# A change to a kernel

A Trainium2 kernel in Tile for eight cores. Each change is traced through the code before it is run; then its result is given, and at the end why.

## The inputs

From the reference program:

~~~python
D_MODEL = 1024
BATCH = 1
SEQ = 256
DEPTH = 1
MEM_LEN = 256
EPS = 1e-6
NEG_INF = -1e30
BIG = 1e30
GLA_HEADS = 4
GLA_DK = 64
GLA_DV = 128
GLA_RANK = 16
GLA_TAU = 16.0
GLA_CHUNK = 64
NSA_HEADS = 8
NSA_KV_GROUPS = 2
NSA_HPG = NSA_HEADS // NSA_KV_GROUPS
NSA_DH = 64
CMP_BLOCK = 32
CMP_STRIDE = 16
CMP_HIDDEN = 128
SLC_BLOCK = 64
SLC_TOPK = 16
WINDOW = 512
Q_BLOCK = 128
REL_BUCKETS = 32
REL_MAX_DIST = 2048
XA_HEADS = 4
XA_DH = D_MODEL // XA_HEADS
PEER_HEADS = 8
PEER_NKEYS = 128
PEER_EXPERTS = PEER_NKEYS * PEER_NKEYS
PEER_TOPK = 16
PEER_DKEY = 128
PEER_TOKEN_CHUNK = 128
IN_SIZES = (GLA_HEADS * GLA_DK, GLA_HEADS * GLA_DK, GLA_HEADS * GLA_DV, GLA_HEADS * GLA_DV, GLA_RANK,
            NSA_HEADS * NSA_DH,
            NSA_KV_GROUPS * NSA_DH, NSA_KV_GROUPS * NSA_DH,
            NSA_KV_GROUPS * NSA_DH, NSA_KV_GROUPS * NSA_DH,
            NSA_KV_GROUPS * NSA_DH, NSA_KV_GROUPS * NSA_DH,
            NSA_HEADS * 3)
IN_COLS = sum(IN_SIZES)
~~~

The reference program's inputs, by name, type and shape, before any split over the cores:

~~~text
x: bfloat16 [1, 256, 1024]
mem: bfloat16 [1, 256, 1024]
rel_bias: bfloat16 [32, 8]
norm_mix: bfloat16 [1, 1024]
w_in: bfloat16 [1, 1024, 2856]
gla_gate_w2: bfloat16 [1, 16, 256]
gla_gate_b: bfloat16 [1, 256]
gla_out_norm: bfloat16 [1, 128]
cmp_pos_k: bfloat16 [1, 32, 64]
cmp_pos_v: bfloat16 [1, 32, 64]
cmp_k_w1: bfloat16 [1, 2048, 128]
cmp_k_w2: bfloat16 [1, 128, 64]
cmp_v_w1: bfloat16 [1, 2048, 128]
cmp_v_w2: bfloat16 [1, 128, 64]
w_out: bfloat16 [1, 1024, 1024]
norm_xattn: bfloat16 [1, 1024]
norm_mem: bfloat16 [1, 1024]
xa_wq: bfloat16 [1, 1024, 1024]
xa_wk: bfloat16 [1, 1024, 1024]
xa_wv: bfloat16 [1, 1024, 1024]
xa_wo: bfloat16 [1, 1024, 1024]
norm_ffn: bfloat16 [1, 1024]
peer_wq: bfloat16 [1, 1024, 1024]
peer_subkeys: bfloat16 [1, 8, 2, 128, 64]
peer_down: bfloat16 [1, 16384, 1024]
peer_up: bfloat16 [1, 16384, 1024]
norm_final: bfloat16 [1024]
~~~

## The kernel

This version passes the check below. Parts that the changes do not touch are left out, as marked.

~~~python
import math
import numpy as np
import concourse.bass as bass
from concourse import mybir
F32 = mybir.dt.float32
F16 = mybir.dt.float16
BF16 = mybir.dt.bfloat16
U8 = mybir.dt.uint8
U32 = mybir.dt.uint32
ALU = mybir.AluOpType
ACT = mybir.ActivationFunctionType
AX = mybir.AxisListType
# ... lines 13 to 57 left out
def kernel(tc, ins, outs, debug=None):
# ... lines 59 to 67 left out
    dma = nc.sync.dma_start
# ... lines 69 to 78 left out
    ):
        def ps(dt=F32):
            n = 512 if dt == F32 else 1024
            return psp.tile([128, n], dt, name="bank", tag="bank")
# ... lines 83 to 87 left out
        def evac(out_ap, in_ap):
            _flip[0] ^= 1
            if _flip[0]:
                nc.vector.tensor_copy(out=out_ap, in_=in_ap)
            else:
                nc.scalar.copy(out=out_ap, in_=in_ap)
        def after(inst, prior):
            tc.add_manual_dep(inst.ins, prior.ins.name,
                              mybir.DependencyInfo(mybir.DependencyClass.Sync, mybir.DependencyReason.DATA), reason="load order")
        def follow(inst, prior):
            tc.add_manual_dep(inst.ins, prior.ins.name,
                              mybir.DependencyInfo(mybir.DependencyClass.NoSync, mybir.DependencyReason.DATA), reason="engine order")
# ... lines 100 to 108 left out
        dma(out=x_sb[:, 0, :], in_=xr[:, 0, :])
# ... lines 110 to 121 left out
        id16 = ka[:, 0:256].bitcast(F16)
        idb = ka[:, 256:512].bitcast(BF16)
# ... lines 124 to 128 left out
        iota = kb[:, 0:256].bitcast(BF16)
        selm = kb[:, 256:384].bitcast(BF16)
        maskt = kb[:, 384:640]
# ... lines 132 to 151 left out
        dma(out=wt[:, :, 320:336], in_=w_in[:, :, 1536:1552])
# ... lines 153 to 162 left out
        gw2 = cst.tile([16, 64], BF16, name="gw2")
        gdma(out=gw2[:], in_=ins["gla_gate_w2"][0][:, bass.ds(ghd64, 64)])
        gb = cst.tile([64, 1], BF16, name="gb")
        gdma(out=gb[:], in_=ins["gla_gate_b"][0][bass.ds(ghd64, 64)].unsqueeze(1))
        prow = cst.tile([16, 256], BF16, name="prow")
        gdma(out=prow[0:8, :], in_=ins["cmp_pos_k"][0].rearrange("(m l) d -> m (l d)", l=4))
        gdma(out=prow[8:16, :], in_=ins["cmp_pos_v"][0].rearrange("(m l) d -> m (l d)", l=4))
        gon = cst.tile([128, 64], BF16, name="gon")
        gdma(out=gon[:], in_=ins["gla_out_norm"][0][bass.ds(gown * 64, 64)].partition_broadcast(128))
        gdma(out=kb[:], in_=t_b[:, :])
        cw2 = cst.tile([128, 2, 64], BF16, name="cw2")
        for n, nm in enumerate(("k", "v")):
            gdma(out=cw2[:, n], in_=ins[f"cmp_{nm}_w2"][0])
        xq = wk.tile([128, 256], BF16, name="xq")
        xown = ins["x"][0].rearrange("(t r p) d -> r t p d", t=2, p=16)
        for j in range(4):
            for t in range(2):
                gdma(out=xq[32 * j + 16 * t:32 * j + 16 * t + 16, :],
                     in_=xown[bass.ds(gpid, 1), t, :, 256 * j:256 * j + 256])
        gf = cst.tile([128, 256], BF16, name="gf")
        for j in range(4):
            gdma(out=gf[32 * j:32 * j + 32, :], in_=ins["norm_final"][256 * j:256 * j + 256].partition_broadcast(32))
        skn = wk.tile([128, 16, 64], BF16, name="skn")
# ... lines 186 to 192 stand in the diff
        xwq = wts.tile([128, 8, 1024], BF16, name="xwq", offset=16384)
        xwqr = ins["xa_wq"][0].rearrange("(k p) c -> p k c", p=128)
        downT = wts.tile([128, 8, 16, 128], BF16, name="downT", offset=32768)
        ups = [wts.tile([128, 8, 1024], BF16, name="up%d" % n, offset=16384 * n) for n in range(2)]
        upr = ins["peer_up"][0].rearrange("(i p) d -> p i d", p=128)
        def load_up(prior):
            for b in range(4):
                d = dma(out=ups[b // 2][:, 4 * (b % 2):4 * (b % 2) + 4], in_=upr[:, 4 * b:4 * b + 4])
                after(d, prior)
        iotax = cst.tile([128, 128, 8], BF16, name="iotax")
        nc.gpsimd.tensor_copy(out=iotax[:], in_=iota.unsqueeze(2).to_broadcast([128, 128, 8]))
        iotak = cst.tile([128, 16, 16], BF16, name="iotak")
        nc.gpsimd.tensor_copy(out=iotak[:], in_=iota16.unsqueeze(2).to_broadcast([128, 16, 16]))
        def rstd_from(ms, out_ap, scale=1.0):
            l = tmp.tile([128, 2], F32, name="lnt")
            n = ms.shape[1]
            nc.scalar.activation(l[:, 0:n], ms, ACT.Ln, bias=eps[:], scale=scale)
            nc.scalar.activation(out_ap, l[:, 0:n], ACT.Exp, scale=-0.5)
        def norm_T(src, gi, dst, interleaved=False, behind=None):
            ss = tmp.tile([128, 2], F32, name="ss2")
            junk = sh.tile([128, 1024], F32, name="junk", offset=49248)
            for t in range(2):
                sq = nc.scalar.activation(junk[:], src[:, t, :], ACT.Square, accum_out=ss[:, t:t + 1])
                if behind is not None:
                    follow(sq, behind)
            rs = tmp.tile([128, 2], F32, name="rs2")
            rstd_from(ss[:], rs[:], 1.0 / 1024)
            hn = sh.tile([128, 2, 1024], F16, name="hn", offset=53344)
            for t in range(2):
                nc.vector.tensor_scalar(out=hn[:, t], in0=src[:, t, :], scalar1=rs[:, t:t + 1], scalar2=None, op0=ALU.mult)
            for kk in range(2):
                p = ps(F16)
                for k in range(4):
                    for t in range(2):
                        c = 4 * kk + k
                        blk = hn[:, t, c:1024:8] if interleaved else hn[:, t, c * 128:c * 128 + 128]
                        nc.tensor.transpose(p[:, k * 256 + t * 128:k * 256 + t * 128 + 128], blk, id16)
                for k in range(4):
                    o = dst[:, 4 * kk + k, :]
                    i = p[:, k * 256:k * 256 + 256]
                    g = gi[:, 4 * kk + k:4 * kk + k + 1]
                    if k % 2:
                        nc.scalar.mul(o, i, g)
                    else:
                        nc.vector.tensor_scalar(out=o, in0=i, scalar1=g, scalar2=None, op0=ALU.mult)
        g0T = cst.tile([128, 8], F32, name="g0T")
        gT = cst.tile([128, 3, 8], F32, name="gT")
        pg = ps(BF16)
        nc.tensor.transpose(pg[:, 0:8], g0row[:], idb[0:8, 0:8])
        nc.vector.tensor_copy(out=g0T[:], in_=pg[:, 0:8])
        hnT = sh.tile([128, 8, 256], F16, name="hnT", offset=35136)
        norm_T(x_sb, g0T, hnT)
        pr = ps()
        nc.tensor.matmul(pr[0:1, :], lhsT=relc[:], rhs=oh[:], start=True, stop=True)
        rrow = cst.tile([1, 512], BF16, name="rrow")
        nc.scalar.copy(out=rrow[:], in_=pr[0:1, :])
        dma(out=rdram[:, :], in_=rrow[:])
        hank = cst.tile([128, 384], BF16, name="hank")
        hsrc = bass.AP(tensor=rdram[:, :].tensor, offset=0, ap=[[1, 128], [1, 384]])
        dma(out=hank[:], in_=hsrc)
        cw1 = sh.tile([128, 2, 8, 2, 128], BF16, name="cw1", offset=14656)
        for n, nm in enumerate(("k", "v")):
            dma(out=cw1[:, n], in_=ins[f"cmp_{nm}_w1"][0].rearrange("(m p t) h -> p m t h", p=128, t=2))
        mem_sb = sh.tile([128, 2, 1024], BF16, name="mem_sb", offset=31040)
        dma(out=mem_sb[:], in_=ins["mem"][0].rearrange("(t p) d -> p t d", p=128))
        wkv = sh.tile([128, 2, 8, 128], BF16, name="wkv", offset=22848)
        dma(out=wkv[:, 0], in_=ins["xa_wk"][0].rearrange("(p k) c -> p k c", k=8))
        dma(out=wkv[:, 1], in_=ins["xa_wv"][0].rearrange("(p k) c -> p k c", k=8))
# ... lines 261 to 267 stand in the diff
            pg = ps(BF16)
            nc.tensor.transpose(pg[:, 0:16], grow[:], idb[0:16, 0:16])
            for two in range(2):
                nc.tensor.transpose(pg[:, 32 + 16 * two:48 + 16 * two], prow[:, two:256:2], idb[0:16, 0:16])
            nc.vector.tensor_copy(out=gT[:, 0:2], in_=pg[:, 0:16].rearrange("p (a b) -> p a b", a=2))
            nc.gpsimd.tensor_copy(out=gT[:, 2], in_=gmem[:])
            posT = cst.tile([128, 2, 2, 8], F16, name="posT")
            nc.vector.tensor_copy(out=posT[:], in_=pg[:, 32:64].rearrange("p (a b c) -> p a b c", a=2, b=2))
            return posT
        def projT(c0, c1):
            p = ps()
# ... lines 279 to 285 left out
        nc.scalar.copy(out=kwT[:], in_=p[0:64, 0:256])
        p = projT(0, 128)
        qk = sh.tile([64, 2, 256], F32, name="qk", offset=47200)
        nc.scalar.mul(qk[:, 0, :], p[0:64, 0:256], 0.125)
        nc.vector.tensor_copy(out=qk[:, 1, :], in_=p[64:128, 0:256])
        p = ps()
        nc.tensor.matmul(p[0:64, 0:256], lhsT=gw2[:], rhs=glrT[:], start=True, stop=True)
        gbf = cst.tile([64, 1], F32, name="gbf")
        nc.vector.tensor_copy(out=gbf[:], in_=gb[:])
        az = tmp.tile([64, 256], F32, name="az", bufs=1)
        nc.scalar.activation(az[:], p[0:64, 0:256], ACT.Abs, bias=gbf[:])
        zz = wk.tile([64, 256], F32, name="zz", tag="zz")
        nc.vector.tensor_scalar(out=zz[:], in0=p[0:64, 0:256], scalar1=gbf[:], scalar2=0.0, op0=ALU.add, op1=ALU.min)
        nc.scalar.activation(az[:], az[:], ACT.Exp, scale=-1.0)
        nc.scalar.activation(az[:], az[:], ACT.Ln, bias=1.0)
        nc.vector.tensor_tensor(out=zz[:], in0=zz[:], in1=az[:], op=ALU.subtract)
        bT = wk.tile([64, 256], F32, name="bT", tag="bT")
        ones = cst.tile([64, 256], F32, name="ones")
# ... lines 304 to 310 left out
        at = wk.tile([128, 3, 128], F16, name="at")
        nc.gpsimd.memset(at[:], 0.0)
        HALF = (128, 64, 32)
        fr = tmp.tile([64, 3, 256], F32, name="fr", bufs=1)
        for n, L in enumerate(HALF):
            hv = lambda a: a.rearrange("p (b h l) -> p b h l", h=2, l=L)
# ... lines 317 to 325 left out
        for n in range(2):
            for two in range(2):
                nc.gpsimd.tensor_copy(out=win[:, n, :, two, 15:16], in_=posT[:, two, n, :].unsqueeze(2))
                for g in range(4):
                    base = p[64 * two + 32 * n:64 * two + 32 * n + 32, g:g + 1]
                    src = bass.AP(tensor=base.tensor, offset=base.offset, ap=[list(base.ap[0]), [4, 8], [16, 15]])
# ... lines 332 to 334 left out
                    else:
                        nc.scalar.copy(out=o, in_=src)
        zn = sh.tile([128, 2, 323], F32, name="zn", offset=43328)
        v16 = sh.tile([128, 2, 320], F16, name="v16", offset=45920)
        for t in range(2):
            p = ps()
            for k in range(8):
                nc.tensor.matmul(p[:, 0:323], lhsT=hnT[:, k, 128 * t:128 * t + 128], rhs=wn[:, k, :], start=(k == 0), stop=(k == 7))
            nc.scalar.copy(out=zn[:, t, :], in_=p[:, 0:323])
            nc.vector.tensor_copy(out=v16[:, t, :], in_=p[:, 0:320])
        gates = wk.tile([128, 2, 3], F32, name="gates")
        nc.scalar.activation(gates[:], zn[:, :, 320:323], ACT.Exp, scale=-1.0)
        nc.vector.tensor_scalar(out=gates[:], in0=gates[:], scalar1=1.0, scalar2=None, op0=ALU.add)
        nc.vector.reciprocal(out=gates[:], in_=gates[:])
        nc.vector.tensor_tensor(out=gates[:, 0, 0:1], in0=gates[:, 0, 0:1], in1=any31, op=ALU.mult)
        o_sb = wk.tile([128, 2, 128], F16, name="o_sb")
        kinds = ((kwT, 256, 2), (ksT, 192, 1))
        lall = wk.tile([128, 2, 3], F32, name="lall")
        pes = []
        for t in range(2):
            nk = 128 * (t + 1)
            qs = nqT[:, 128 * t:128 * t + 128]
            pS = ps()
            for n, (kT, _, _) in enumerate(kinds):
                o = pS[:, 256 * n:256 * n + nk]
                nc.tensor.matmul(o, lhsT=jb, rhs=hank[:, 128 - 128 * t:256], start=(n == 0), stop=False, skip_group_check=True)
                nc.tensor.matmul(o, lhsT=qs, rhs=kT[:, 0:nk], start=False, stop=True, skip_group_check=True)
            nm = tmp.tile([128, 2], F32, name="nm")
            nc.vector.tensor_reduce(out=nm[:], in_=pS[:].rearrange("p (a b) -> p a b", a=2)[:, :, 0:nk], axis=AX.X, op=ALU.max, negate=True)
            pe = tmp.tile([128, 2, 256], F16, name="pe")
# ... lines 365 to 440 stand in the diff
                nc.tensor.matmul(p[:, 16 * n:16 * n + 16], lhsT=cw1[:, n, m // 2, m % 2, :], rhs=win[:, n, m // 2, m % 2, :],
                                 start=(n == 0 and m == 0), stop=(m == 15), skip_group_check=True)
        ca = tmp.tile([128, 2, 16], F32, name="ca")
        nc.vector.tensor_copy(out=ca[:], in_=p[:, 0:32].rearrange("p (a b) -> p a b", a=2))
        xx = tmp.tile([128, 2, 15], F32, name="cxx")
        nc.vector.tensor_tensor(out=xx[:], in0=ca[:, :, 0:15], in1=ca[:, :, 15:16].to_broadcast([128, 2, 15]), op=ALU.add)
        u = tmp.tile([128, 2, 15], F32, name="cu")
        nc.vector.tensor_tensor(out=u[:], in0=xx[:], in1=xx[:], op=ALU.mult)
        nc.vector.tensor_scalar(out=u[:], in0=u[:], scalar1=0.044715, scalar2=1.0, op0=ALU.mult, op1=ALU.add)
        nc.vector.tensor_tensor(out=u[:], in0=u[:], in1=xx[:], op=ALU.mult)
        nc.scalar.activation(u[:], u[:], ACT.Exp, scale=-2.0 * math.sqrt(2.0 / math.pi))
        nc.vector.tensor_scalar(out=u[:], in0=u[:], scalar1=1.0, scalar2=None, op0=ALU.add)
        nc.vector.reciprocal(out=u[:], in_=u[:])
        cg = tmp.tile([128, 2, 15], F16, name="cg")
        nc.vector.tensor_tensor(out=cg[:], in0=u[:], in1=xx[:], op=ALU.mult)
        p = ps()
# ... lines 457 to 459 left out
        p = ps()
        nc.tensor.matmul(p[0:15, 0:64], lhsT=cg[:, 1], rhs=cw2[:, 1, :], start=True, stop=True)
        vcm = wk.tile([15, 64], F16, name="vcm")
        nc.scalar.copy(out=vcm[:], in_=p[0:15, 0:64])
        pC = ps()
        for t in range(2):
            c0 = 31 if t else 159
            o = pC[:, 16 * t:16 * t + 15]
            nc.tensor.matmul(o, lhsT=jb, rhs=hank[:, c0:c0 + 16 * 14 + 1:16], start=(t == 0), stop=False, skip_group_check=True)
            nc.tensor.matmul(o, lhsT=nqT[:, 128 * t:128 * t + 128], rhs=kcT[:], start=False, stop=True, skip_group_check=True)
# ... lines 470 to 472 left out
        for t in range(2):
            nc.scalar.activation(pc[:, t, 0:15], pC[:, 16 * t:16 * t + 15], ACT.Exp, bias=nmc[:, t:t + 1], accum_out=lall[:, t, 0:1])
        gl = wk.tile([128, 2, 3], F32, name="gl")
        nc.vector.reciprocal(out=gl[:], in_=lall[:])
        nc.vector.tensor_tensor(out=gl[:], in0=gl[:], in1=gates[:], op=ALU.mult)
        pT = ps(F16)
        for t in range(2):
# ... lines 480 to 485 stand in the diff
            for n, (_, vo, _) in enumerate(kinds):
                for kt in range(t + 1):
                    nc.tensor.matmul(pO[:, 64 * n:64 * n + 64], lhsT=pts[:, n, kt, :], rhs=v16[:, kt, vo:vo + 64],
                                     start=(n == 0 and kt == 0), stop=(kt == t), skip_group_check=True)
            nc.tensor.matmul(pO[:, 128:192], lhsT=ptc[:, 128 * t:128 * t + 128], rhs=vcm[:], start=False, stop=True, skip_group_check=True)
            acc = tmp.tile([128, 64], F32, name="nacc")
# ... lines 492 to 497 stand in the diff
        oT = wk.tile([128, 256], F16, name="oT")
        nc.vector.tensor_copy(out=oT[:], in_=pT[:, 0:256])
        psend = wts.tile([128, 2, 1024], F16, name="psend", offset=2048)
        for t in range(2):
            for hf in range(2):
                p = ps()
                nc.tensor.matmul(p[:], lhsT=oT[:, 128 * t:128 * t + 128], rhs=wo2[:, 512 * hf:512 * hf + 512], start=True, stop=True)
                o = psend[:, t, 512 * hf:512 * hf + 512]
                if hf:
                    ps_copy = nc.scalar.copy(out=o, in_=p[:])
                else:
                    nc.vector.tensor_copy(out=o, in_=p[:])
        kvall = wk.tile([128, 8, 512], F16, name="kvall")
        def allgather(dst, src, pat, **kw):
            with tc.collective(replica_groups=GROUPS, shared_outs=[dst], sems=1, **kw) as cc:
                inc = cc.remote_dma_broadcast_einops(dst, src, remote_sem=cc.sems[0], repeat=pat)
                cc.wait_inc(cc.sems[0], inc, acquire=[dst])
        def alltoall(dst, src, pat):
# ... lines 516 to 562 stand in the diff
        pwq_dma = dma(out=pwq[:], in_=ins["peer_wq"][0].rearrange("(k p) c -> p k c", p=128))
        def col_proj(lhs_of, w):
            p = ps()
            for k in range(8):
                for j in range(4):
                    nc.tensor.matmul(p[32 * j:32 * j + 32, 0:256], lhsT=lhs_of(k), rhs=w[:, k, 256 * j:256 * j + 256],
                                     start=(k == 0), stop=(k == 7))
            return p
        def local_rstd(h, nm):
            ss = tmp.tile([128, 1], F32, name="lss")
            jk = tmp.tile([128, 256], F32, name="ljk", bufs=1)
            nc.scalar.activation(jk[:], h[:], ACT.Square, accum_out=ss[:])
            p = ps()
            nc.tensor.matmul(p[:, 0:1], lhsT=bm, rhs=ss[:], start=True, stop=True)
            rs = tmp.tile([128, 1], F32, name="lrs")
            nc.vector.tensor_scalar(out=rs[:], in0=p[:, 0:1], scalar1=1e-6, scalar2=None, op0=ALU.add)
            nc.gpsimd.tensor_tensor(out=rs[:], in0=rs[:], in1=pw[:, 0:1], op=ALU.pow)
            return rs
        def transpose_local(src, dst, gi=None):
            p = ps(F16)
            for q in range(2):
                nc.tensor.transpose(p[:, 128 * q:128 * q + 128], src[:, 128 * q:128 * q + 128], id16)
            pv = p[:, 0:256].rearrange("p (q j t) -> p q j t", q=2, j=4)
            if gi is None:
                nc.vector.tensor_copy(out=dst[:], in_=p[:, 0:256].rearrange("p (q c) -> p q c", q=2))
            else:
                for q in range(2):
                    g = gT[:, gi, :].rearrange("p (j q) -> p q j", q=2)[:, q, :].unsqueeze(2).to_broadcast([128, 4, 32])
                    nc.vector.tensor_tensor(out=dst[:, q, :].rearrange("p (j t) -> p j t", j=4), in0=pv[:, q], in1=g, op=ALU.mult)
        def select_sum(parts):
            p = ps()
            for t in range(2):
                for j in range(4):
                    nc.tensor.matmul(p[32 * j:32 * j + 32, 0:256], lhsT=selm[:, 32 * t:32 * t + 32],
                                     rhs=parts[t][:, 256 * j:256 * j + 256], start=(t == 0), stop=(t == 1))
            return p
        p = select_sum([prec[:, 0, :], prec[:, 1, :]])
        h1f = wk.tile([128, 256], F16, name="h1f", tag="glrT")
        h1f_op = nc.vector.tensor_tensor(out=h1f[:], in0=p[:, 0:256], in1=xq[:], op=ALU.add)
        after(xwo_dma, h1f_op)
        after(pwq_dma, h1f_op)
        h1 = wk.tile([128, 256], F32, name="h1")
        nc.vector.tensor_tensor(out=h1[:], in0=p[:, 0:256], in1=xq[:], op=ALU.add)
        hn2T = wk.tile([128, 2, 128], F16, name="hn2T", tag="kwT")
# ... lines 607 to 612 stand in the diff
        transpose_local(q16, qT)
        pS = ps()
        for q in range(2):
# ... lines 616 to 621 stand in the diff
        l = tmp.tile([128, 1], F32, name="xl")
        nc.scalar.activation(pe[:], pS[:, 0:256], ACT.Exp, bias=nm[:], accum_out=l[:])
        nc.vector.reciprocal(out=l[:], in_=l[:])
        pn = wk.tile([128, 256], F16, name="xpn", tag="xpn")
# ... lines 626 to 631 stand in the diff
            for mc in range(2):
                nc.tensor.matmul(pA[:, 32 * cidx:32 * cidx + 32], lhsT=kvall[:, cidx, 256 + 128 * mc:384 + 128 * mc],
                                 rhs=pnT[:, mc, 32 * h:32 * h + 32], start=(cidx == 0 and mc == 0), stop=(mc == 1), skip_group_check=True)
# ... lines 635 to 649 stand in the diff
            i = h2[32 * j:32 * j + 32, :]
            r = rs[32 * j:32 * j + 32, :]
            if j % 2:
                nc.scalar.mul(o, i, r)
            else:
                nc.vector.tensor_scalar(out=o, in0=i, scalar1=r, scalar2=None, op0=ALU.mult)
        hall = sh.tile([32, 8, 1024], F16, name="hall", offset=0)
        allgather(hall[:], hsend[:], "R p c -> S p R c")
# ... lines 658 to 663 stand in the diff
        scores = []
        for q in range(2):
            p = ps()
            for j in range(4):
                nc.tensor.matmul(p[32 * j:32 * j + 32, 0:256], lhsT=pqT[:, q, 32 * j:32 * j + 32], rhs=bd[:, 2 * j + q, :], start=True, stop=True)
            s = tmp.tile([128, 2, 128], F32, name="sk")
            nc.scalar.copy(out=s[:], in_=p[:, 0:256].rearrange("p (a b) -> p a b", a=2))
            scores.append(s)
        hT = sh.tile([128, 8, 256], F16, name="hT", offset=49152)
        for k in range(8):
            p = ps(F16)
            for r in range(8):
                nc.tensor.transpose(p[:, 32 * r:32 * r + 32], hall[:, r, 128 * k:128 * k + 128], id16[0:32, 0:32])
# ... lines 677 to 688 stand in the diff
                for k in range(8):
                    nc.tensor.matmul(p[:, 256 * ii:256 * ii + 256], lhsT=downT[:, k, i, :], rhs=hT[:, k, :],
                                     start=(ii == 0 and k == 0), stop=(k == 7), skip_group_check=True)
            nc.scalar.activation(gel[:, 2 * ib:2 * ib + 2, :].rearrange("p a b -> p (a b)"), p[:], ACT.Gelu_apprx_tanh)
        ge = tmp.tile([128, 2, 16], F32, name="gex", bufs=1)
        euler = cst.tile([128, 16], F32, name="euler")
        nc.gpsimd.memset(euler[:], math.e)
        tvs = wk.tile([128, 2, 16], F32, name="tvs")
        for q in range(2):
# ... lines 698 to 710 left out
            nc.vector.tensor_tensor(out=cand[:], in0=v[:, 0, :].unsqueeze(2).to_broadcast([128, 16, 16]),
                                    in1=v[:, 1, :].unsqueeze(1).to_broadcast([128, 16, 16]), op=ALU.add)
# ... lines 713 to 715 left out
            c2 = tmp.tile([128, 256], F32, name="cand2", bufs=1)
# ... lines 717 to 721 left out
            nc.vector.tensor_scalar(out=ge[:, q], in0=tv, scalar1=tv[:, 0:1], scalar2=None, op0=ALU.subtract)
# ... lines 723 to 728 left out
            eng = nc.vector if q else nc.gpsimd
            eq = tmp.tile([128, 2, 16, 16], BF16, name="eq")
            nc.vector.tensor_tensor(out=eq[:], in0=iotak[:].unsqueeze(1).to_broadcast([128, 2, 16, 16]),
                                    in1=abf[:].unsqueeze(2).to_broadcast([128, 2, 16, 16]), op=ALU.is_equal)
            eng.tensor_tensor(out=eq[:], in0=eq[:], in1=ixf[:].unsqueeze(3).to_broadcast([128, 2, 16, 16]), op=ALU.mult)
            nc.vector.tensor_reduce(out=ent[:, 0:2, q, :], in_=eq[:].rearrange("p h a k -> p h k a"), axis=AX.X, op=ALU.add)
        gl = tmp.tile([128, 2], F32, name="gsum")
        nc.vector.tensor_reduce(out=gl[:], in_=ge[:], axis=AX.X, op=ALU.add)
        nc.vector.reciprocal(out=gl[:], in_=gl[:])
        nc.vector.tensor_tensor(out=ent[:, 2], in0=ge[:], in1=gl[:].unsqueeze(2).to_broadcast([128, 2, 16]), op=ALU.mult)
        entT = wk.tile([128, 3, 32], F32, name="entT")
        nc.vector.transpose(out=entT[:].rearrange("p a b -> p (a b)"), in_=ent[:].rearrange("p a q k -> p (a q k)"))
        ent16 = wk.tile([128, 3, 32], BF16, name="ent16")
        nc.vector.tensor_copy(out=ent16[:], in_=entT[:])
        grecv = []
        for t in range(2):
            gsend = sh.tile([128, 8, 16, 16], BF16, name="gsend%d" % t, offset=16384 + 4096 * t)
            for half in range(2):
                c = 2 * t + half
                ohs = stg.tile([128, 2, 1024], BF16, name="dst")
# ... lines 749 to 765 stand in the diff
            gr = sh.tile([128, 8, 16, 16], BF16, name="grecv%d" % t, offset=24576 + 4096 * t)
            alltoall(gr[:], gsend[:], "R p S i t -> S p R i t")
            grecv.append(gr)
        act = sh.tile([128, 16, 2, 8, 16], BF16, name="act", offset=40960)
        yrecv = []
        for t in range(2):
            for ib in range(8):
                sl = slice(2 * ib, 2 * ib + 2)
                nc.vector.tensor_tensor(out=act[:, sl, t],
                                        in0=gel[:, sl, :].rearrange("p a (r t c) -> p a r t c", r=8, t=2)[:, :, :, t, :],
                                        in1=grecv[t][:].rearrange("p r i c -> p i r c")[:, sl], op=ALU.mult)
            py = [ps() for _ in range(2)]
# ... lines 778 to 781 left out
            ysend = sh.tile([128, 1024], BF16, name="ysend%d" % t, offset=53248 + 2048 * t)
            nc.vector.tensor_copy(out=ysend[:, 0:512], in_=py[0][:])
            nc.scalar.copy(out=ysend[:, 512:1024], in_=py[1][:])
            yr = sh.tile([128, 1024], BF16, name="yrecv%d" % t, offset=16384 + 2048 * t)
            alltoall(yr[:], ysend[:], "R (S p) c -> S (R p) c")
            yrecv.append(yr)
        p = select_sum([y[:] for y in yrecv])
        h3 = wk.tile([128, 256], F32, name="h3", tag="zz")
        nc.vector.tensor_tensor(out=h3[:], in0=p[:, 0:256], in1=h2[:], op=ALU.add)
        rs = local_rstd(h3, "c")
        h3g = wk.tile([128, 256], F32, name="h3g", tag="bT")
        nc.vector.tensor_tensor(out=h3g[:], in0=h3[:], in1=gf[:], op=ALU.mult)
        osend = wk.tile([32, 1024], BF16, name="osend", tag="hsend")
        for j in range(4):
            sl = slice(32 * j, 32 * j + 32)
            o = osend[:, 256 * j:256 * j + 256]
            if j == 3:
                nc.scalar.mul(o, h3g[sl, :], rs[sl, :])
            else:
                nc.vector.tensor_scalar(out=o, in0=h3g[sl, :], scalar1=rs[sl, :], scalar2=None, op0=ALU.mult)
# ... lines 802 to 806 left out
~~~

## The check

Each version is built for the chip and then run in the instruction-level simulator with its race detector on. The run must end, and the outputs must be finite and agree with the reference within bounds. A version can fail by a data race, a semaphore race, a deadlock, NaN or inf, wrong values, a read of memory that it has not written, or a refusal by the build. The simulator fills memory that was never written with NaN and refuses most reads of bytes that still belong to an earlier tile. Tile gives a tile its slot at its first write; tiles of one tag take their slots in the order in which the code first writes them, while other ready work may be reordered; a deadlock over slots is found when the kernel is built.

## Change 1, to the kernel above

~~~diff
--- before.py
+++ after.py
@@ -186,7 +186,10 @@
         dn = ins["peer_down"][0].rearrange("(i p) d -> p i d", p=128)
         dstage = {}
         def down_load(b):
-            dst = stg.tile([128, 2, 1024], BF16, name="dst")
+            if b < 4:
+                dst = stg.tile([128, 2, 1024], BF16, name="dst")
+            else:
+                dst = sh.tile([128, 2, 1024], BF16, name="dst%d" % b, offset=(0, 4096, 8192, 35136)[b - 4])
             dstage[b] = dst
             return dma(out=dst[:], in_=dn[:, 2 * b:2 * b + 2])
         wo2 = wts.tile([128, 1024], BF16, name="wo2", offset=0)
@@ -261,7 +264,7 @@
         dma(out=skn[:], in_=ins["peer_subkeys"][0].rearrange("h f k d -> k (h f) d"))
         for h in range(2):
             dma(out=wo2[64 * h:64 * h + 64, :], in_=ins["w_out"][0][bass.ds(pid * 64 + 512 * h, 64), :])
-        for b in range(2):
+        for b in range(8):
             down_load(b)
         dma(out=xwq[:, 0:4], in_=xwqr[:, 0:4])
         def late_constants():
@@ -365,76 +368,6 @@
             for n, (_, _, gi) in enumerate(kinds):
                 nc.scalar.activation(pe[:, n, 0:nk], pS[:, 256 * n:256 * n + nk], ACT.Exp, bias=nm[:, n:n + 1], accum_out=lall[:, t, gi:gi + 1])
             pes.append(pe)
-        d3 = tmp.tile([64, 3, 256], F32, name="d3", bufs=1)
-        def centred(eng, out, blk, refpos):
-            bv = bT[:].rearrange("p (n b) -> p n b", b=blk)
-            eng.tensor_tensor(out=out.rearrange("p (n b) -> p n b", b=blk), in0=bv,
-                              in1=bv[:, :, refpos:refpos + 1].to_broadcast([64, 256 // blk, blk]), op=ALU.subtract)
-        dd = tmp.tile([64, 256], F32, name="dd", bufs=1)
-        ed = tmp.tile([64, 2, 256], F32, name="ed", bufs=1)
-        centred(nc.gpsimd, dd[:], 32, 16)
-        for n, L in enumerate(HALF):
-            nb = 128 // L
-            hv = lambda a_: a_.rearrange("p (b h l) -> p b h l", h=2, l=L)
-            bv, dv = hv(bT[:]), hv(d3[:, n])
-            ref = bv[:, :, 0, L - 1:L].to_broadcast([64, nb, L])
-            nc.vector.tensor_tensor(out=dv[:, :, 0], in0=ref, in1=bv[:, :, 0], op=ALU.subtract)
-            nc.vector.tensor_tensor(out=dv[:, :, 1], in0=bv[:, :, 1], in1=ref, op=ALU.subtract)
-        nc.scalar.activation(d3[:], d3[:], ACT.Exp, scale=1.0 / 16.0)
-        nc.vector.tensor_scalar(out=ed[:, 0], in0=dd[:], scalar1=1280.0, scalar2=None, op0=ALU.min)
-        nc.vector.tensor_scalar(out=ed[:, 1], in0=dd[:], scalar1=-1.0, scalar2=1280.0, op0=ALU.mult, op1=ALU.min)
-        edx = nc.scalar.activation(ed[:], ed[:], ACT.Exp, scale=1.0 / 16.0)
-        nc.vector.tensor_tensor(out=fr[:], in0=fr[:], in1=d3[:], op=ALU.mult)
-        nc.vector.tensor_tensor(out=ed[:], in0=ed[:], in1=qk[:], op=ALU.mult)
-        p = ps()
-        nc.tensor.matmul(p[:, 0:128], lhsT=fr[:, 0, 0:128], rhs=fr[:, 0, 128:256], start=True, stop=True)
-        nc.scalar.copy(out=at[:, 2, :], in_=p[:, 0:128])
-        p = ps()
-        zrow = cst.tile([1, 256], F16, name="zrow")
-        nc.gpsimd.memset(zrow[:], 0.0)
-        nc.tensor.matmul(p[:, 0:256], lhsT=zrow[:, 0:128], rhs=zrow[:], start=True, stop=False, skip_group_check=True)
-        def block(s0, t0, L, lhs, rhs, tile):
-            o = 128 * tile
-            nc.tensor.matmul(p[s0:s0 + L, o + t0:o + t0 + L], lhsT=lhs[:, o + s0:o + s0 + L], rhs=rhs[:, o + t0:o + t0 + L],
-                             start=False, stop=True, skip_group_check=True)
-        for m in range(4):
-            for t in range(2):
-                block(32 * m, 32 * m, 32, ed[:, 1], ed[:, 0], t)
-        for m in range(2):
-            for t in range(2):
-                block(64 * m, 64 * m + 32, 32, fr[:, 2], fr[:, 2], t)
-        for t in range(2):
-            block(0, 64, 64, fr[:, 1], fr[:, 1], t)
-        nc.vector.copy_predicated(out=at[:, 0:2, :].rearrange("p a b -> p (a b)"), mask=maskt, data=p[:, 0:256])
-        ptss = []
-        for t in range(2):
-            pe = pes[t]
-            pT = ps(F16)
-            for n in range(2):
-                for kt in range(t + 1):
-                    nc.tensor.transpose(pT[:, (2 * n + kt) * 128:(2 * n + kt) * 128 + 128], pe[:, n, 128 * kt:128 * kt + 128], id16)
-            pts = tmp.tile([128, 2, 2, 128], F16, name="pts")
-            nc.vector.tensor_copy(out=pts[:, :, 0:t + 1, :], in_=pT[:, 0:512].rearrange("p (a b c) -> p a b c", a=2, b=2)[:, :, 0:t + 1, :])
-            ptss.append(pts)
-        silu = wk.tile([128, 2, 64], F32, name="silu")
-        grz = zn[:, :, 64:128]
-        nc.scalar.activation(silu[:], grz, ACT.Exp, scale=-1.0)
-        nc.vector.tensor_scalar(out=silu[:], in0=silu[:], scalar1=1.0, scalar2=None, op0=ALU.add)
-        nc.vector.reciprocal(out=silu[:], in_=silu[:])
-        nc.gpsimd.tensor_tensor(out=silu[:], in0=silu[:], in1=grz, op=ALU.mult)
-        for t in range(2):
-            nc.gpsimd.tensor_tensor(out=silu[:, t, :], in0=silu[:, t, :], in1=gon[:], op=ALU.mult)
-        for t in range(2):
-            p = ps()
-            pairs = ((0, 0),) if t == 0 else ((2, 0), (1, 1))
-            for n, (a, tk) in enumerate(pairs):
-                nc.tensor.matmul(p[:, 0:192], lhsT=at[:, a, :], rhs=v16[:, tk, 0:192], start=(n == 0), stop=(n == len(pairs) - 1))
-            ss = tmp.tile([128, 1], F32, name="gss")
-            jk = tmp.tile([128, 128], F32, name="gjk", bufs=1)
-            nc.scalar.activation(jk[:].rearrange("p (a b) -> p a b", a=2), p[:, 0:256].rearrange("p (a b) -> p a b", a=2)[:, :, 0:64], ACT.Square, accum_out=ss[:])
-            rs = tmp.tile([128, 1], F32, name="grs")
-            rstd_from(ss[:], rs[:], 1.0 / 128)
-            nc.vector.scalar_tensor_tensor(out=o_sb[:, t, 0:64], in0=p[:, 0:64], scalar=rs[:], in1=silu[:, t, :], op0=ALU.mult, op1=ALU.mult)
         p = ps()
         for n in range(2):
             for m in range(16):
@@ -480,6 +413,76 @@
             nc.tensor.transpose(pT[0:15, 128 * t:128 * t + 128], pc[:, t, 0:15], id16)
         ptc = tmp.tile([15, 256], F16, name="ptc", bufs=1)
         nc.scalar.copy(out=ptc[:], in_=pT[0:15, 0:256])
+        d3 = tmp.tile([64, 3, 256], F32, name="d3", bufs=1)
+        def centred(eng, out, blk, refpos):
+            bv = bT[:].rearrange("p (n b) -> p n b", b=blk)
+            eng.tensor_tensor(out=out.rearrange("p (n b) -> p n b", b=blk), in0=bv,
+                              in1=bv[:, :, refpos:refpos + 1].to_broadcast([64, 256 // blk, blk]), op=ALU.subtract)
+        dd = tmp.tile([64, 256], F32, name="dd", bufs=1)
+        ed = tmp.tile([64, 2, 256], F32, name="ed", bufs=1)
+        centred(nc.gpsimd, dd[:], 32, 16)
+        for n, L in enumerate(HALF):
+            nb = 128 // L
+            hv = lambda a_: a_.rearrange("p (b h l) -> p b h l", h=2, l=L)
+            bv, dv = hv(bT[:]), hv(d3[:, n])
+            ref = bv[:, :, 0, L - 1:L].to_broadcast([64, nb, L])
+            nc.vector.tensor_tensor(out=dv[:, :, 0], in0=ref, in1=bv[:, :, 0], op=ALU.subtract)
+            nc.vector.tensor_tensor(out=dv[:, :, 1], in0=bv[:, :, 1], in1=ref, op=ALU.subtract)
+        nc.scalar.activation(d3[:], d3[:], ACT.Exp, scale=1.0 / 16.0)
+        nc.vector.tensor_scalar(out=ed[:, 0], in0=dd[:], scalar1=1280.0, scalar2=None, op0=ALU.min)
+        nc.vector.tensor_scalar(out=ed[:, 1], in0=dd[:], scalar1=-1.0, scalar2=1280.0, op0=ALU.mult, op1=ALU.min)
+        nc.scalar.activation(ed[:], ed[:], ACT.Exp, scale=1.0 / 16.0)
+        nc.vector.tensor_tensor(out=fr[:], in0=fr[:], in1=d3[:], op=ALU.mult)
+        ed_op = nc.vector.tensor_tensor(out=ed[:], in0=ed[:], in1=qk[:], op=ALU.mult)
+        p = ps()
+        nc.tensor.matmul(p[:, 0:128], lhsT=fr[:, 0, 0:128], rhs=fr[:, 0, 128:256], start=True, stop=True)
+        nc.scalar.copy(out=at[:, 2, :], in_=p[:, 0:128])
+        p = ps()
+        zrow = cst.tile([1, 256], F16, name="zrow")
+        nc.gpsimd.memset(zrow[:], 0.0)
+        nc.tensor.matmul(p[:, 0:256], lhsT=zrow[:, 0:128], rhs=zrow[:], start=True, stop=False, skip_group_check=True)
+        def block(s0, t0, L, lhs, rhs, tile):
+            o = 128 * tile
+            nc.tensor.matmul(p[s0:s0 + L, o + t0:o + t0 + L], lhsT=lhs[:, o + s0:o + s0 + L], rhs=rhs[:, o + t0:o + t0 + L],
+                             start=False, stop=True, skip_group_check=True)
+        for m in range(4):
+            for t in range(2):
+                block(32 * m, 32 * m, 32, ed[:, 1], ed[:, 0], t)
+        for m in range(2):
+            for t in range(2):
+                block(64 * m, 64 * m + 32, 32, fr[:, 2], fr[:, 2], t)
+        for t in range(2):
+            block(0, 64, 64, fr[:, 1], fr[:, 1], t)
+        nc.vector.copy_predicated(out=at[:, 0:2, :].rearrange("p a b -> p (a b)"), mask=maskt, data=p[:, 0:256])
+        ptss = []
+        for t in range(2):
+            pe = pes[t]
+            pT = ps(F16)
+            for n in range(2):
+                for kt in range(t + 1):
+                    nc.tensor.transpose(pT[:, (2 * n + kt) * 128:(2 * n + kt) * 128 + 128], pe[:, n, 128 * kt:128 * kt + 128], id16)
+            pts = tmp.tile([128, 2, 2, 128], F16, name="pts")
+            nc.vector.tensor_copy(out=pts[:, :, 0:t + 1, :], in_=pT[:, 0:512].rearrange("p (a b c) -> p a b c", a=2, b=2)[:, :, 0:t + 1, :])
+            ptss.append(pts)
+        silu = wk.tile([128, 2, 64], F32, name="silu")
+        grz = zn[:, :, 64:128]
+        nc.scalar.activation(silu[:], grz, ACT.Exp, scale=-1.0)
+        nc.vector.tensor_scalar(out=silu[:], in0=silu[:], scalar1=1.0, scalar2=None, op0=ALU.add)
+        follow(nc.vector.reciprocal(out=silu[:], in_=silu[:]), ed_op)
+        nc.gpsimd.tensor_tensor(out=silu[:], in0=silu[:], in1=grz, op=ALU.mult)
+        for t in range(2):
+            nc.gpsimd.tensor_tensor(out=silu[:, t, :], in0=silu[:, t, :], in1=gon[:], op=ALU.mult)
+        for t in range(2):
+            p = ps()
+            pairs = ((0, 0),) if t == 0 else ((2, 0), (1, 1))
+            for n, (a, tk) in enumerate(pairs):
+                nc.tensor.matmul(p[:, 0:192], lhsT=at[:, a, :], rhs=v16[:, tk, 0:192], start=(n == 0), stop=(n == len(pairs) - 1))
+            ss = tmp.tile([128, 1], F32, name="gss")
+            jk = tmp.tile([128, 128], F32, name="gjk", bufs=1)
+            gsq = nc.scalar.activation(jk[:].rearrange("p (a b) -> p a b", a=2), p[:, 0:256].rearrange("p (a b) -> p a b", a=2)[:, :, 0:64], ACT.Square, accum_out=ss[:])
+            rs = tmp.tile([128, 1], F32, name="grs")
+            rstd_from(ss[:], rs[:], 1.0 / 128)
+            nc.vector.scalar_tensor_tensor(out=o_sb[:, t, 0:64], in0=p[:, 0:64], scalar=rs[:], in1=silu[:, t, :], op0=ALU.mult, op1=ALU.mult)
         for t in range(2):
             pts = ptss[t]
             pO = ps()
@@ -492,6 +495,41 @@
             nc.vector.tensor_scalar(out=acc[:], in0=pO[:, 0:64], scalar1=gl[:, t, 2:3], scalar2=None, op0=ALU.mult)
             nc.vector.scalar_tensor_tensor(out=acc[:], in0=pO[:, 64:128], scalar=gl[:, t, 1:2], in1=acc[:], op0=ALU.mult, op1=ALU.add)
             nc.vector.scalar_tensor_tensor(out=o_sb[:, t, 64:128], in0=pO[:, 128:192], scalar=gl[:, t, 0:1], in1=acc[:], op0=ALU.mult, op1=ALU.add)
+        memT = sh.tile([128, 8, 256], F16, name="memT", offset=39232)
+        norm_T(mem_sb, gT[:, 2, :], memT, interleaved=True, behind=gsq)
+        kvs = wk.tile([128, 512], F16, name="kvs")
+        p = ps()
+        for k in range(8):
+            nc.tensor.matmul(p[:, 0:256], lhsT=wkv[:, 0, k, :], rhs=memT[:, k, :], start=(k == 0), stop=(k == 7))
+        evac(kvs[:, 0:256], p[:, 0:256])
+        p = ps()
+        for t in range(2):
+            for k in range(8):
+                nc.tensor.matmul(p[:, 128 * t:128 * t + 128], lhsT=memT[:, k, 128 * t:128 * t + 128], rhs=wkv[:, 1, k, :],
+                                 start=(t == 0 and k == 0), stop=(k == 7), skip_group_check=True)
+        evac(kvs[:, 256:512], p[:, 0:256])
+        _dn = [0]
+        def down_evac(i, o, p):
+            if i >= 4:
+                evac(o, p)
+            else:
+                nc.scalar.copy(out=o, in_=p)
+        def down_tiles(count):
+            for b in range(_dn[0], _dn[0] + count):
+                dst = dstage[b]
+                for ii in range(2):
+                    p = ps(BF16)
+                    for k in range(8):
+                        nc.tensor.transpose(p[:, 128 * k:128 * k + 128], dst[:, ii, 128 * k:128 * k + 128], idb)
+                    down_evac(2 * b + ii, downT[:, :, 2 * b + ii, :], p[:].rearrange("p (k e) -> p k e", k=8))
+            _dn[0] += count
+        bd = wk.tile([128, 8, 256], BF16, name="bd")
+        nc.gpsimd.memset(bd[:], 0.0)
+        p = ps(BF16)
+        for h in range(8):
+            nc.tensor.transpose(p[:, 128 * h:128 * h + 128], skn[:, 2 * h:2 * h + 2, :].rearrange("p a b -> p (a b)"), idb)
+        nc.vector.tensor_copy(out=bd[0:64, :, 0:128], in_=p[0:64, :].rearrange("p (h k) -> p h k", h=8))
+        nc.vector.tensor_copy(out=bd[64:128, :, 128:256], in_=p[64:128, :].rearrange("p (h k) -> p h k", h=8))
         pT = ps(F16)
         for t in range(2):
             nc.tensor.transpose(pT[:, 128 * t:128 * t + 128], o_sb[:, t, :], id16)
@@ -516,47 +554,12 @@
             with tc.collective(replica_groups=GROUPS, shared_outs=[dst], sems=1) as cc:
                 inc = cc.remote_dma_broadcast_einops(dst, src, remote_sem=cc.sems[0], rearrange=pat)
                 cc.wait_inc(cc.sems[0], inc, acquire=[dst])
-        _dn = [0]
-        def down_evac(i, o, p):
-            if i >= 4:
-                evac(o, p)
-            else:
-                nc.scalar.copy(out=o, in_=p)
-        def down_tiles(count):
-            for b in range(_dn[0], _dn[0] + count):
-                dst = dstage[b]
-                for ii in range(2):
-                    p = ps(BF16)
-                    for k in range(8):
-                        nc.tensor.transpose(p[:, 128 * k:128 * k + 128], dst[:, ii, 128 * k:128 * k + 128], idb)
-                    down_evac(2 * b + ii, downT[:, :, 2 * b + ii, :], p[:].rearrange("p (k e) -> p k e", k=8))
-            _dn[0] += count
+        down_tiles(2)
         prec = wts.tile([128, 2, 1024], F16, name="prec", offset=6144)
         alltoall(prec[:], psend[:], "R (S p) t c -> S (R p) t c")
         xwq_dma = dma(out=xwq[:, 4:8], in_=xwqr[:, 4:8])
         after(xwq_dma, ps_copy)
-        memT = sh.tile([128, 8, 256], F16, name="memT", offset=39232)
-        norm_T(mem_sb, gT[:, 2, :], memT, interleaved=True, behind=edx)
-        kvs = wk.tile([128, 512], F16, name="kvs")
-        p = ps()
-        for k in range(8):
-            nc.tensor.matmul(p[:, 0:256], lhsT=wkv[:, 0, k, :], rhs=memT[:, k, :], start=(k == 0), stop=(k == 7))
-        evac(kvs[:, 0:256], p[:, 0:256])
-        p = ps()
-        for t in range(2):
-            for k in range(8):
-                nc.tensor.matmul(p[:, 128 * t:128 * t + 128], lhsT=memT[:, k, 128 * t:128 * t + 128], rhs=wkv[:, 1, k, :],
-                                 start=(t == 0 and k == 0), stop=(k == 7), skip_group_check=True)
-        evac(kvs[:, 256:512], p[:, 0:256])
         allgather(kvall[:], kvs[:], "R p f -> S p R f", stream="kv")
-        down_tiles(2)
-        bd = wk.tile([128, 8, 256], BF16, name="bd")
-        nc.gpsimd.memset(bd[:], 0.0)
-        p = ps(BF16)
-        for h in range(8):
-            nc.tensor.transpose(p[:, 128 * h:128 * h + 128], skn[:, 2 * h:2 * h + 2, :].rearrange("p a b -> p (a b)"), idb)
-        nc.vector.tensor_copy(out=bd[0:64, :, 0:128], in_=p[0:64, :].rearrange("p (h k) -> p h k", h=8))
-        nc.vector.tensor_copy(out=bd[64:128, :, 128:256], in_=p[64:128, :].rearrange("p (h k) -> p h k", h=8))
         xwo = sh.tile([128, 8, 1024], BF16, name="xwo", offset=0)
         xwo_dma = dma(out=xwo[:], in_=ins["xa_wo"][0].rearrange("(k p) c -> p k c", p=128))
         pwq = sh.tile([128, 8, 1024], BF16, name="pwq", offset=16384)
@@ -607,6 +610,7 @@
         transpose_local(h1f, hn2T, 0)
         rs = local_rstd(h1f, "a")
         p = col_proj(lambda k: hn2T[:, k % 2, 32 * (k // 2):32 * (k // 2) + 32], xwq)
+        down_tiles(1)
         q16 = wk.tile([128, 256], F16, name="q16", tag="nqT")
         nc.vector.tensor_scalar(out=q16[:], in0=p[:, 0:256], scalar1=rs[:], scalar2=1.0 / 16.0, op0=ALU.mult, op1=ALU.mult)
         qT = wk.tile([128, 2, 128], F16, name="qT", tag="ksT")
@@ -616,6 +620,7 @@
             for h in range(4):
                 nc.tensor.matmul(pS[32 * h:32 * h + 32, 0:256], lhsT=qT[:, q, 32 * h:32 * h + 32], rhs=kvall[:, 2 * h + q, 0:256],
                                  start=(q == 0), stop=(q == 1))
+        down_tiles(1)
         nm = tmp.tile([128, 1], F32, name="xnm")
         nc.vector.tensor_reduce(out=nm[:], in_=pS[:, 0:256], axis=AX.X, op=ALU.max, negate=True)
         pe = wk.tile([128, 256], F32, name="xpe", tag="bT")
@@ -626,6 +631,7 @@
         nc.vector.tensor_scalar(out=pn[:], in0=pe[:], scalar1=l[:], scalar2=None, op0=ALU.mult)
         pnT = wk.tile([128, 2, 128], F16, name="xpnT", tag="xpnT")
         transpose_local(pn, pnT)
+        down_tiles(1)
         pA = ps()
         for cidx in range(8):
             h = cidx // 2
@@ -635,15 +641,15 @@
         xoT = wk.tile([128, 8, 32], F16, name="xoT")
         nc.vector.tensor_copy(out=xoT[:], in_=pA[:, 0:256].rearrange("p (r t) -> p r t", r=8))
         p = col_proj(lambda k: xoT[:, k, :], xwo)
+        down_tiles(1)
         h2f = wk.tile([128, 256], F16, name="h2f", tag="xpn")
         h2f_op = nc.vector.tensor_tensor(out=h2f[:], in0=p[:, 0:256], in1=h1[:], op=ALU.add)
-        for b in range(2, 4):
-            after(down_load(b), h2f_op)
         h2 = wk.tile([128, 256], F32, name="h2")
         nc.vector.tensor_tensor(out=h2[:], in0=p[:, 0:256], in1=h1[:], op=ALU.add)
         rs = local_rstd(h2f, "b")
         hn3T = wk.tile([128, 2, 128], F16, name="hn3T", tag="xpnT")
         transpose_local(h2f, hn3T, 1)
+        down_tiles(1)
         hsend = wk.tile([32, 1024], F16, name="hsend", tag="hsend")
         for j in range(4):
             o = hsend[:, 256 * j:256 * j + 256]
@@ -658,6 +664,8 @@
         p = col_proj(lambda k: hn3T[:, k % 2, 32 * (k // 2):32 * (k // 2) + 32], pwq)
         pq16 = wk.tile([128, 256], F16, name="pq16")
         pq_copy = nc.scalar.mul(pq16[:], p[:, 0:256], rs[:])
+        load_up(pq_copy)
+        down_tiles(1)
         pqT = wk.tile([128, 2, 128], F16, name="pqT")
         transpose_local(pq16, pqT)
         ent = wk.tile([128, 3, 2, 16], F32, name="ent")
@@ -677,12 +685,6 @@
             nc.scalar.mul(hT[:, k, :], p[:, 0:256], gT[:, 1, k:k + 1])
         gel = sh.tile([128, 16, 256], BF16, name="gel", offset=32768)
         for ib in range(8):
-            if ib >= 2:
-                down_tiles(1)
-                if ib + 2 < 8:
-                    down_load(ib + 2)
-                if ib + 2 == 7:
-                    load_up(pq_copy)
             p = ps()
             for ii in range(2):
                 i = 2 * ib + ii
@@ -749,17 +751,15 @@
                 ov = ohs[:].rearrange("p a (i t) -> p a i t", t=8)
                 def per_t(n):
                     return ent16[:, n, 8 * c:8 * c + 8].unsqueeze(1).to_broadcast([128, 128, 8])
-                nc.vector.tensor_tensor(out=ov[:, 0], in0=iotax[:], in1=per_t(0), op=ALU.is_equal)
                 nc.vector.tensor_tensor(out=ov[:, 1], in0=iotax[:], in1=per_t(1), op=ALU.is_equal)
-                if half == 0:
-                    for tt in range(8):
-                        nc.scalar.mul(ov[:, 0, :, tt], ov[:, 0, :, tt], entT[:, 2, 8 * c + tt:8 * c + tt + 1])
-                else:
-                    nc.vector.tensor_tensor(out=ov[:, 0], in0=ov[:, 0], in1=per_t(2), op=ALU.mult)
+                ow = ohs[:, 0, :].rearrange("p (t i) -> p t i", t=8)
+                for tt in range(8):
+                    nc.vector.tensor_scalar(out=ow[:, tt], in0=iota, scalar1=entT[:, 0, 8 * c + tt:8 * c + tt + 1],
+                                            scalar2=entT[:, 2, 8 * c + tt:8 * c + tt + 1], op0=ALU.is_equal, op1=ALU.mult)
                 for b in range(2):
                     p = ps()
                     for tt in range(4):
-                        nc.tensor.matmul(p[:, 128 * tt:128 * tt + 128], lhsT=ov[:, 1, :, 4 * b + tt], rhs=ov[:, 0, :, 4 * b + tt],
+                        nc.tensor.matmul(p[:, 128 * tt:128 * tt + 128], lhsT=ov[:, 1, :, 4 * b + tt], rhs=ow[:, 4 * b + tt],
                                          start=(tt == 0), stop=(tt == 3), skip_group_check=True)
                     o = gsend[:].rearrange("p c i t -> p (c i) t")[:, :, 8 * half + 4 * b:8 * half + 4 * b + 4]
                     nc.scalar.copy(out=o, in_=p[:].rearrange("p (t i) -> p i t", t=4))
~~~

### Trace

1. Hunks, in order.
- `down_load`: for `b < 4` tag `dst` of `stg`; for b = 4..7, new tiles `dst4`..`dst7` in `sh` at offsets 0, 4096, 8192, 35136.
- Early loads: `range(2)` becomes `range(8)`.
- The GLA block (`d3`, `ed`, `at`, `ptss`, `silu`) moves after `ptc`; `edx` goes, `ed_op` and `gsq` are named, and a `follow` is added on the reciprocal.
- `memT`, `kvs`, the `down_tiles` definition and `bd` move ahead of the `oT` transposes.
- `down_tiles(2)` moves before `prec`.
- `down_tiles(1)` is added six times: after the q projection, the `pS` matmuls, `pnT`, the `xwo` projection, `hn3T` and `pq_copy`.
- Loads 2 and 3 after `h2f_op`, and the loads, transposes and `load_up` of the `ib` loop, go; `load_up(pq_copy)` moves up.
- One-hot: the first operand becomes `ow`, built by `tensor_scalar`.

2. Sizes of the new tiles. `[128, 2, 1024]` BF16 is 2·1024·2 = 4096 bytes per partition. So `dst4` is 0..4096, `dst5` 4096..8192, `dst6` 8192..12288, `dst7` 35136..39232.

3. Does `dst7` overwrite `hnT`? `hnT` is `[128, 8, 256]` F16 at 35136, 4096 bytes, exactly the same range. Its write by `norm_T` precedes the load in the code, and its reads in the `zn` loop follow. The load is ordered behind the release of `hnT`, which depends on all its accessors. Those reads need `hnT` and the projection weights, not any down load. The load of `dst7` merely comes late. What occupied 0..12288 earlier is in left-out lines; the early loads can have to wait there too.

4. Loads 0..3 on tag `dst`. The `bufs` of `stg` is left out. If it is 2, load 2 waits for the transposes of `dst0` in `down_tiles(2)`. Those need `dst0`, `idb` and a bank, and no load behind load 2 on which an earlier bank hangs can be shown from the printed lines. No failure follows from here.

5. Moved GLA block. `pes`, `zn`, `v16`, `fr`, `qk` and `bT` are written before it, and `gl`, `vcm`, `ptc` before the `pO` loop. `at[:, 0:2]` is still zeroed by `memset` before `copy_predicated`. `o_sb[:, t, 0:64]` and `64:128` are both written before the `oT` transposes. `follow(reciprocal, ed_op)` is an order on VectorE between instructions already in that code order, and `gsq` is an ACT square ahead of the ACT squares of `norm_T`. No back edge. The zeroing matmul with `start=True` still covers all 256 columns and 128 partitions before the blocks with `start=False`, so the `has_written` bits are set and the blocks add onto zero, as the Trainium skill's PSUM page describes.

6. Does the `xwo` region stay free? `xwo = sh.tile([128, 8, 1024], BF16, name="xwo", offset=0)` takes 8·1024·2 = 16384 bytes, 0..16384. It covers `dst4`, `dst5` and `dst6` entirely. Its DMA carries `after(xwo_dma, h1f_op)`. The loads of `dst4`..`dst6` stand before it in the code and wait only for early tiles, while `h1f` needs `prec` through a collective. So the three down tiles hold the bytes when `xwo` asks for them, and its first write waits until all three are released.

7. When are they released? Walking `_dn`: `down_tiles(2)` before `prec` takes b = 0, 1. After the q projection: b = 2. After `pS`: b = 3. After `pnT`: b = 4. Then `pA`, `xoT`, and `p = col_proj(lambda k: xoT[:, k, :], xwo)`. Only then b = 5. b = 6 follows `transpose_local(h2f, hn3T, 1)`, b = 7 follows `pq_copy`. So `dst4` is freed before the `xwo` projection, but `dst5` and `dst6` have their only readers behind it in the code.

8. Could the transposes of b = 5 and b = 6 be pulled ahead, since they have no data dependence on `xwo`? Each writes `p = ps(BF16)`, and every `ps` call is `psp.tile(..., name="bank", tag="bank")`. `col_proj` also begins with `p = ps()`. Tiles of one tag are first written in code order, so the bank of b = 5 cannot be first written before the bank of the `xwo` projection. The first write to that bank is a matmul with `rhs=w[:, k, ...]`, k = 0, which reads `xwo`.

9. The cycle: the `xwo` DMA waits for the release of `dst5` (4096..8192) and `dst6` (8192..12288); their release waits for their transposes; those wait for their bank turn behind the `xwo` projection; the projection waits for the `xwo` DMA. For `dst6` there is a further data route: the bank of `hn3T` stands before it, and its input `h2f` comes from that projection.

10. Could `xwo` take the bytes first and `dst5`, `dst6` come after it? The order would need loads that are ready after the input projections to be held past `h1f_op`, a collective later; no line holds them. `pwq` at 16384..32768 touches none of the down tiles, so it neither helps nor adds to the cycle.

11. Remaining places. `gel` at 32768..40960 covers `dst7`, whose transposes come before `gel`'s banks: fine. `load_up` into 0..32768 of `wts` covers `prec`, `psend` and `xwq`, whose readers all precede `pq_copy`. `ow` is 8·128 = 1024 elements of `ohs[:, 0]`; the weight and index scalars come from `entT`, F32 `[P, 1]`, the weight as in the removed `nc.scalar.mul`. `iota` is 256 bytes of U8, 128 BF16 values, matching `ow[:, tt]`. The equality and product give the same one-hot weight, unrounded in the scalar. `rhs=ow[:, 4 * b + tt]` is 128 columns. Legal.

12. Weighing: the only fault found is the cycle of steps 6 to 9 over bytes 4096..12288 of `sh` and the bank tag. It rests on printed offsets and code order and does not depend on timing. A slot deadlock is found when the kernel is built, ahead of any value or race. The forecast is a deadlock.

Verdict before the run: it deadlocks (chance of passing: 8 in 100).

### Result

The version deadlocked.

~~~text
concourse.bass_interp.DeadlockException: Deadlock detected!
Tile xwo_751 (needed by I-752, InstDMACopy from kernel.py::564) is waiting for a slot of tag 'offset=0 bytes=16384 bufs=1 align_bytes=32' of pool 'sh' (bufs=1); live tiles on the bytes of that tag's free slots: dst5_266, dst6_268.
If tiles on the same bytes must be live at the same time, give one of them other bytes, for example with offset= or a larger ring window.
Core 0, ins I-924, InstMatmult from kernel.py::571 deadlocked waiting for instruction I-752, InstDMACopy from kernel.py::564 to complete in instruction I-924
Core 0, ins I-925, InstMatmult from kernel.py::571 deadlocked waiting for instruction I-752, InstDMACopy from kernel.py::564 to complete in instruction I-925
Core 0, ins I-925, InstMatmult from kernel.py::571 deadlocked waiting for instruction I-924, InstMatmult from kernel.py::571 to start in instruction I-925
Core 0, ins I-926, InstMatmult from kernel.py::571 deadlocked waiting for instruction I-924, InstMatmult from kernel.py::571 to start in instruction I-926
Core 0, ins I-927, InstMatmult from kernel.py::571 deadlocked waiting for instruction I-926, InstMatmult from concourse/kernel
~~~

## Trying a fix

Step 9's cycle: xwo_751's load, I-752, waits on dst5_266 and dst6_268, while matmul I-924 waits for I-752. A repair must place tiles 5 and 6 ahead of the xwo projection's bank and keep the count at eight. The printed message is cut.

~~~diff
--- before.py
+++ after.py
@@ -632,5 +632,5 @@
         pnT = wk.tile([128, 2, 128], F16, name="xpnT", tag="xpnT")
         transpose_local(pn, pnT)
-        down_tiles(1)
+        down_tiles(3)
         pA = ps()
         for cidx in range(8):
@@ -642,5 +642,4 @@
         nc.vector.tensor_copy(out=xoT[:], in_=pA[:, 0:256].rearrange("p (r t) -> p r t", r=8))
         p = col_proj(lambda k: xoT[:, k, :], xwo)
-        down_tiles(1)
         h2f = wk.tile([128, 256], F16, name="h2f", tag="xpn")
         h2f_op = nc.vector.tensor_tensor(out=h2f[:], in0=p[:, 0:256], in1=h1[:], op=ALU.add)
@@ -650,5 +649,4 @@
         hn3T = wk.tile([128, 2, 128], F16, name="hn3T", tag="xpnT")
         transpose_local(h2f, hn3T, 1)
-        down_tiles(1)
         hsend = wk.tile([32, 1024], F16, name="hsend", tag="hsend")
         for j in range(4):
~~~

Tiles 4, 5 and 6 are now transposed before the bank of pA, from inputs that need neither xwo nor h2f, so bytes 0 to 12288 come free for the xwo load. The count is 2 + 1 + 1 + 3 + 1 = 8, with tile 7 still after pq_copy and before gel. The risk left is a fault that the deadlock hid, in the left-out pool sizes, the moved blocks or the new one-hot; none is visible in the printed lines. Chance of passing: 85 in 100.

The patched version passed the check.

The run confirms that the build finds no slot deadlock and that the outputs stay within bounds; the patched version was not run on a chip. The patch cures the fault and keeps all eight early loads. It gives up two of the spread places: tiles 5 and 6 no longer follow the `xwo` projection and `hn3T`. The try says that a repair must place tiles 5 and 6 ahead of the projection's bank. That is too strict: as the message says, other bytes for the tiles that must be live together would also break the cycle.

## Why change 1 failed

The rule that decides is Tile's: a tile placed by offset waits for the last use of the tiles written earlier on its bytes, and tiles of one tag are first written in code order. Before the change the down tiles were all `stg` tiles, which share no bytes with `xwo` in `sh`, so their transposes could follow the projection safely.

On a chip. The build stops while the instructions are being ordered, so no program exists and nothing reaches a chip.

The trace in hindsight. Steps 6 to 9 decided it, and they hold: the overlap, the walk of `_dn`, the bank order and the closed cycle. They leave `dst4` out of the cycle, as the message does.

Step 4 left the `bufs` of `stg` open, and step 3 the earlier tiles on bytes 0 to 12288. The patched version keeps these placements and loads and passed, so neither held a second deadlock. It also keeps the moved GLA block and `ow`, so the judgement of steps 5 and 11 that these are harmless is borne out for the check.

To carry over. When staged loads are moved onto bytes that a later tile will take, list each staged tile's last reader and check that it does not wait, through data or through a shared tag such as the PSUM bank, for anything that reads the later tile. The reader may stand after the later tile's load in the code, as the transposes of `dst4` do. Where it does wait, move the reader or give one of the tiles other bytes.
